# A change to a kernel

A Trainium2 kernel in raw Bass. Each change is traced through the code before it is run; then its result is given, and at the end why.

## The inputs

From the reference program:

~~~python
D_MODEL = 1024
BATCH = 1
SEQ = 256
DEPTH = 2
RET_HEADS = 4
RET_DK = 256
RET_DV = 512
RET_CHUNK = 128
MLA_HEADS = 8
MLA_NOPE = 128
MLA_ROPE = 64
MLA_V = 128
MLA_Q_RANK = 256
MLA_KV_RANK = 256
ATTN_Q_BLOCK = 128
MOBA_HEADS = 16
MOBA_DH = D_MODEL // MOBA_HEADS
MOBA_BLOCK = 256
MOBA_TOPK = 3
MOBA_Q_CHUNK = 32
ROPE_THETA = 10000.0
LN_EPS = 1e-5
RMS_EPS = 1e-6
NEG = -1e30
DN_ALPHA = (2.0 * DEPTH) ** 0.25
DN_BETA = (8.0 * DEPTH) ** -0.25
N_EVEN = (DEPTH + 1) // 2
N_ODD = DEPTH // 2
RET_W = RET_HEADS * RET_DV
MLA_W = MLA_HEADS * MLA_V
MOBA_W = MOBA_HEADS * MOBA_DH
EVEN_SPLITS = (RET_HEADS * RET_DK, RET_HEADS * RET_DK, RET_W, RET_W,
               MLA_Q_RANK, MLA_KV_RANK, MLA_ROPE, MLA_W)
EVEN_IN = sum(EVEN_SPLITS)
ODD_SPLITS = (MOBA_W, MOBA_W, MOBA_W, MOBA_W)
ODD_IN = sum(ODD_SPLITS)
DEPTH_2 = 1
CHUNK = 64
ATT_HEADS = 8
ATT_HEAD_DIM = 64
ATT_WIDTH = ATT_HEADS * ATT_HEAD_DIM
N_PREV_CHUNKS = 8
BAND_CHUNKS = N_PREV_CHUNKS + 1
SSD_CONV = 4
def setup_inputs(seed=0):
    out = dict(first_inputs(seed))
    for name, value in second_inputs(seed + 1).items():
        if name != "x":
            out[name + "_2"] = value
    return out
def setup_inputs(seed=0):
    import zlib
    import numpy as np
    out = dict(_drawn_inputs(seed))
    spreads = {}
    factors = {'q_norm_even': 8.0, 'kv_norm_even': 8.0, 'rel_bias_2': 8.0, 'conv_b_2': 6.454}
    for name, (base, spread) in spreads.items():
        noise = np.random.default_rng([zlib.crc32(name.encode()), seed]).standard_normal(out[name].shape)
        drawn = base * np.exp(spread * noise) if base else spread * noise
        out[name] = __import__('jax').numpy.asarray(drawn.astype(out[name].dtype))
    for name, factor in factors.items():
        out[name] = (out[name] * factor).astype(out[name].dtype)
    return out
~~~

## The kernel

This version passes the check below. Parts that the changes do not touch are left out, as marked.

~~~python
from contextlib import ExitStack
import numpy as np
import concourse.bass as bass
from concourse import mybir
F32 = mybir.dt.float32
F32R = mybir.dt.float32r
I32 = mybir.dt.int32
ALU = mybir.AluOpType
ACT = mybir.ActivationFunctionType
AX = mybir.AxisListType.X
P = 128
S = 256
D = 1024
T = S // P
KD = D // P
NCOL = 512
# ... lines 17 to 21 left out
MLA_HEADS, NOPE, ROPE = 8, 128, 64
MOBA_HEADS, DH = 16, 64
BAND_HEADS = 8
SSD_HEADS, SSD_P, SSD_N, SSD_G = 16, 64, 128, 2
CONV_DIM = 1536
CONV_TILES = CONV_DIM // P
# ... lines 28 to 33 left out
C_ID, C_TRI, C_ONES, C_MASK = 0, 128, 256, 384
C_QN, C_KVN, C_LNG, C_LNB, C_MIX, C_MLP, C_SSDN = 768, 770, 772, 788, 804, 812, 820
C_CONV = 829
C_DT, C_A, C_SKIP = 889, 905, 921
C_END = 937
# ... lines 39 to 45 stand in the diff
REST = 3
# ... lines 47 to 49 left out
def shape_tables():
    i = np.arange(P)
    table = np.zeros((P, C_QN), np.float32)
# ... lines 53 to 68 left out
def angle_table(positions):
    i = np.arange(P)
    table = np.zeros((P, E_END), np.float32)
# ... lines 72 to 75 left out
    table[:, E_FROPE] = np.tile(np.float32(1.0) / np.power(np.float32(10000.0), half), P // (ROPE // 2))
# ... lines 77 to 90 left out
    def __init__(self, chunk, src, nk, k0, cols, order=None, rows=0):
        self.chunk, self.src, self.nk, self.k0, self.cols = chunk, src, nk, k0, cols
# ... lines 93 to 104 left out
class Chunk:
    def __init__(self, number, layout, acts, width, epilogue, **info):
        self.n, self.layout, self.acts, self.width, self.epilogue = number, layout, acts, width, epilogue
# ... lines 108 to 113 stand in the diff
        c = Chunk(len(chunks), layout, acts, width, epilogue, **info)
        chunks.append(c)
        return c
    def rows(ap, k0, nk, c0, cols):
        return ap[k0 * P:(k0 + nk) * P, c0:c0 + cols].rearrange("(k p) n -> p k n", p=P)
    def load(c, ap, k0, nk, c0, cols=NCOL, order=None, acts_k0=None, src=None, width=None):
# ... lines 120 to 128 left out
    def step(*s):
        steps.append(s)
# ... lines 131 to 208 left out
        after = []
# ... lines 210 to 267 left out
    (_, first), (_, second), v_end = steps[at:]
# ... lines 269 to 295 left out
    rows_pieces = {}
# ... lines 297 to 339 left out
    step("mix_rows", rows_pieces["out"])
# ... lines 341 to 347 stand in the diff
    step("mix_end", rows_pieces["dt"].n + 2)
    c_dt = rows_pieces["dt"].chunk
    step("dt_copy", c_dt)
    for n in range(3):
        c = chunk("feat", "x", NCOL, "conv_in", dst=4 * n)
        load(c, w["w_in_2"], 0, 4, SX + n * NCOL)
# ... lines 354 to 359 stand in the diff
        load(c, w["w_in_2"], 4, 4, SX + n * NCOL)
# ... lines 361 to 376 left out
        c.pieces[0].full = True
# ... lines 378 to 394 left out
    def second_out(k0, n, nk=4):
# ... lines 396 to 435 left out
def build(nc, w, out):
    chunks, pieces, steps = plan(w)
# ... lines 438 to 440 left out
        if p and p.chunk.n not in order:
            order[p.chunk.n] = len(order)
    down = [c for c in chunks if c.acts == "ff"]
    turn = 0
    for c in sorted(chunks, key=lambda c: order[c.n]):
        if c in down:
            c.pair, c.turn = 2 + down.index(c), None
        elif c.info.get("aside"):
            c.pair, c.turn = 2, None
        else:
# ... lines 451 to 462 stand in the diff
        def sb(name, shape, dt=F32):
            return ctx.enter_context(nc.sbuf_tensor(name, shape, dt))
        def sem(name):
            return ctx.enter_context(nc.semaphore(name))
        cst = sb("cst", [P, C_END])
# ... lines 468 to 471 left out
        res = sb("res", [P, T, D])
        x_hi = sb("x_hi", [P, KD, S], F32R)
        x_lo = sb("x_lo", [P, KD, S], F32R)
# ... lines 475 to 480 left out
        R3 = sb("R3", [P, 4096])
        tmp = sb("tmp", [P, 2048])
# ... lines 483 to 485 left out
        gated = sb("gated", [P, 2, S])
        half_neg_t = sb("half_neg", [P, 1])
        ssd_c = sb("ssd_c", [P, 10, 2 * SSD_HEADS])
# ... lines 489 to 494 stand in the diff
            pass
        cat2_hi = sb("cat2_hi", [P, 16, S], F32R)
        cat2_lo = sb("cat2_lo", [P, 16, S], F32R)
        zb = sb("zb", [P, 4096])
        acc = ctx.enter_context(nc.psum_tensor("acc", [P, 4, 2, 512], F32))
        aux = acc[:, 2:4].rearrange("p a b n -> p (a b) n")
        ident = cst[:, C_ID:C_ID + P]
        tri = cst[:, C_TRI:C_TRI + P]
        ones = cst[:, C_ONES:C_ONES + P]
        causal = cst[:, C_MASK:C_MASK + 3 * P]
        decay = tmp[:, 0:RET_HEADS * 3 * P].rearrange("p (h n) -> p h n", h=RET_HEADS)
        region = {"R1": R1, "R2": R2, "R3": R3, "zb": zb}
        ln_g_col, ln_b_col = cst[:, C_LNG:C_LNG + 16], cst[:, C_LNB:C_LNB + 16]
# ... lines 508 to 513 stand in the diff
                "cat2": (cat2_hi, cat2_lo), "ff": (cat2_hi, cat2_lo)}
        q_pe = R2[:, 0:1024].rearrange("p (g s) -> p g s", g=4)
        k_pe = R2[:, 1024:1280].rearrange("p (g s) -> p g s", g=1)
        bias = zb[:, 2048:4096].rearrange("p (h n) -> p h n", h=BAND_HEADS)
        conv_in = R2[:, 0:CONV_TILES * (S + 3)].rearrange("p (c s) -> p c s", c=CONV_TILES)
# ... lines 519 to 531 left out
        names = ("tables_landed", "decay_landed", "x_landed", "early_landed", "raw_rest0", "raw_rest1", "warm_ready", "x_lo_last", "gb_landed", "bias_landed",
# ... lines 533 to 539 left out
                 "rows_var", "rows_rstd", "rows_half", "rows_done", "rows_turned", "rows_hi", "rows_lo", "normed_hi", "normed_lo", "pool_own", "dve_own", "act_own", "pe_own",
                 "conv_first", "conv_read", "conv_tanh", "dt_copied", "dt_summed", "dt_exp_in", "dt_exp", "dt_ln_in", "dt_ln", "a_ready", "cum_turned", "cums_ready",
# ... lines 542 to 548 stand in the diff
        block = ctx.enter_context(nc.Block())
# ... lines 550 to 557 left out
            def wait(self):
                self.eng.wait_ge(sems[self.last[0]], self.last[1])
# ... lines 560 to 576 left out
        def weights_of(p):
            def tiles(low, b):
                return [b[:, place(p, k * p.cols, low):place(p, k * p.cols, low) + p.cols] for k in range(p.nk)]
            return [tiles(low, b) for low, b in enumerate(room_of(p))]
# ... lines 581 to 649 left out
        def hi_prep(eng, own, n):
            hi_first(eng, own, n)
            hi_rest(eng, own, n)
# ... lines 653 to 683 left out
        MLA_COPIES = 4 + 1 + 1 + 1 + 4 + 2
        MOBA_COPIES = MLA_COPIES + 6
        late = set()
        for s0, s1, s2 in zip(steps, steps[1:], steps[2:]):
            if s0[0] == "piece" and s1[0] == "mlp_split":
                late |= {s0[1].n - 1, s0[1].n}
        late |= {p.n for p in pieces if p.chunk.acts == "cat" and p.k0 == 20}
        mix_at = [s[0] for s in steps].index("mix_rows")
        v_piece, dt_piece, *_ = [s[1][0] for s in steps[mix_at:] if s[0] == "rows_of"]
        conv_piece = pieces[dt_piece.n + 1]
        waiting = {at for at, (s0, s1) in enumerate(zip(steps, steps[1:])) if s0[0] in ("piece", "rest") and s1[0] in ("scores", "ssd_cb")}
        held = {s0[1].n for s0, s1 in zip(steps, steps[1:]) if s0[0] == "piece" and s1[0] == "mlp_split"}
        TURNS = {("ssd", 0): 0, "mlp": 4}
        Z_READS = max(c.read_count for c in chunks if c.epilogue == "silu_tok")
# ... lines 698 to 719 left out
        by = lambda e, f=None: [c.read_count for c in chunks if c.epilogue == e and (f is None or f(c))]
        GATE_READS = by("silu_feat", lambda c: True)
# ... lines 722 to 728 stand in the diff
                r, width, c0 = i
                if r == "R1" and width == 2048:
                    return R1[:, :].rearrange("p (t n) -> p t n", t=T)[:, :, c0:c0 + NCOL]
                if width == 2048:
                    return region[r][:, :].rearrange("p (t n) -> p t n", t=T)[:, :, c0:c0 + NCOL]
                base = (c0 // 2048) * 2048 if width == 1024 else 2048
                v = region[r][:, base:base + T * width].rearrange("p (t n) -> p t n", t=T)
                return v[:, :, c0 - base:c0 - base + c.width]
            r, c0 = i
            return region[r][:, c0:c0 + 1024].rearrange("p (b n) -> p b n", b=2)
        @block.sync
        def _(sp):
# ... lines 741 to 744 left out
            def swap(c):
                pr, m = rot_products(rot_n[c.n]), 1 if c.width == P else 4
                sp.wait_ge(*due("acc_read_act", c.read_count))
                for q in range(4):
                    sp.dma_start(pr[32 * (q ^ 1):32 * (q ^ 1) + 32, 1, 0:m, :], pr[32 * q:32 * q + 32, 0, 0:m, :]).then_inc(rot_swapped[rot_n[c.n] % 2], 16)
            for p in loading:
# ... lines 751 to 758 left out
                elif n == 3:
                    sp.dma_start(cst[:, :], w["tables"]).then_inc(sems["tables_landed"], 16)
                elif n == 6:
                    sp.dma_start(res[:, :, :], w["x"].rearrange("(t p) n -> p t n", p=P)).then_inc(sems["x_landed"], 16)
# ... lines 763 to 771 left out
                for i, src in enumerate(p.srcs):
                    dst = raw[:, p.slot, i * per:(i + 1) * per]
                    if len(src.shape) == 3:
                        dst = dst.rearrange("p (a b) -> p a b", a=src.shape[1])
                    if n < 2 and i:
                        if n == 0:
                            load_x_T(1)
                        sp.dma_start(dst, src).then_inc(sems[f"raw_rest{n}"], 16)
                        continue
                    sp.dma_start(dst, src).then_inc(raw_landed[p.slot], 16)
            for t in range(T):
                for h in range(2):
# ... lines 784 to 787 left out
                    sp.dma_start(out[t * P:(t + 1) * P, h * NCOL:(h + 1) * NCOL], tmp[:, o:o + NCOL]).then_inc(sems["out_landed"], 16)
            sp.wait_ge(*due("out_landed", 64))
        @block.tensor
        def _(pe):
# ... lines 792 to 823 left out
            def keep_busy(bank, count):
                for _ in range(count):
                    ins = pe.matmul(bank[:, 0:S], ident, cst[:, 0:S], start=True, stop=True)
                own(ins)
# ... lines 828 to 861 left out
            def products_of(p, ks):
                c = p.chunk
                hi, lo = acts[c.acts]
# ... lines 865 to 873 left out
                wh, wl = weights_of(p)
# ... lines 875 to 881 left out
                for k in ks:
# ... lines 883 to 889 left out
                    if c.layout == "tok":
                        for t in range(T):
                            o = acc[:, c.pair, t, 0:p.cols]
                            xh, xl = hi[:, ka, t * P:(t + 1) * P], lo[:, ka, t * P:(t + 1) * P]
# ... lines 894 to 911 left out
            def products_of_tokens(p, t, k0=0, k1=4):
                c = p.chunk
                hi, lo = acts[c.acts]
                wh, wl = weights_of(p)
                o = acc[:, c.pair, t, 0:p.cols]
                for k in range(k0, k1):
# ... lines 918 to 921 left out
                    xh, xl = hi[:, ka, t * P:(t + 1) * P], lo[:, ka, t * P:(t + 1) * P]
# ... lines 923 to 931 left out
            def last_columns(p, h):
                c = p.chunk
                hi, lo = acts[c.acts]
                wh, wl = weights_of(p)
                cs = slice(h * S, (h + 1) * S)
                o = acc[:, down[0].pair, h, 0:S]
                for k in range(p.nk):
                    ka = p.k0 % 16 + k
                    xh, xl = hi[:, ka, P:2 * P], lo[:, ka, P:2 * P]
                    pe.matmul(o, xh, wh[k][:, cs], start=k == 0, stop=False)
                    pe.matmul(o, xh, wl[k][:, cs], start=False, stop=False)
                    ins = pe.matmul(o, xl, wh[k][:, cs], start=False, stop=k == p.nk - 1)
                own(ins, "piece_used" if h else "tokens_used")
# ... lines 945 to 958 stand in the diff
                            for j in range(4):
                                k = 4 * h + j
                                ins = pe.matmul(acc[32 * j:32 * j + 32, c.pair, 0, ts], w_hi[:, p.home, place(p, 0, 0) + 32 * k:place(p, 0, 0) + 32 * k + 32].bitcast(F32), x[:, k, ts].bitcast(F32),
                                                start=(h == 0 and x is hi), stop=(h > 0 and x is lo), skip_group_check=True)
                else:
# ... lines 964 to 972 stand in the diff
                        ins = pe.matmul(o, lo[:, p.k0 + k, ts], wh[k], start=False, stop=stop)
                if t:
# ... lines 975 to 992 stand in the diff
                c = p.chunk
                if t == 0 and p is c.pieces[0]:
                    before = by_turn[c.turn - 2]
                    pe.wait_ge(*due("acc_read_" + before.reader, before.read_count))
# ... lines 997 to 1007 left out
            def mlp_turn(half):
# ... lines 1009 to 1011 left out
                pe.wait_ge(*due("acc_read_dve", SSD_READS[half]))
# ... lines 1013 to 1040 left out
            for s in steps:
# ... lines 1042 to 1052 left out
                elif kind == "turn_rows":
# ... lines 1054 to 1063 stand in the diff
                        pe.wait_ge(*due("rot_ready", 4))
# ... lines 1065 to 1076 left out
                elif kind == "ret_values":
                    h = i
                    pe.wait_ge(*due("ret_decayed", h + 1))
                    pe.wait_ge(*due("acc_read_act", 4))
# ... lines 1081 to 1104 left out
                elif kind == "scores":
# ... lines 1106 to 1108 left out
                    if a == 0:
                        pe.wait_ge(*due("ret_lo", 8))
                        pe.wait_ge(*due("acc_read_act", MLA_COPIES - 4))
                        pe.wait_ge(*due("rope_ready", 2))
                    if a == 4:
                        pe.wait_ge(*due("acc_read_act", MLA_COPIES - 2))
                    if a == 8:
                        pe.wait_ge(*due("rope_ready", 4))
# ... lines 1117 to 1123 stand in the diff
                    blocks = ((0, 0, P), (P, P, S))
# ... lines 1125 to 1157 left out
                elif kind == "values" and i < 8:
# ... lines 1159 to 1162 left out
                    else:
                        pe.wait_ge(*due("acc_read_act", MLA_COPIES))
# ... lines 1165 to 1170 left out
                elif kind == "values" and i % 2:
                    a = i - 1
                    u = UNIT[a]
# ... lines 1174 to 1180 stand in the diff
                        v, h0 = R3[:, 2048:3072].rearrange("p (t n) -> p t n", t=T), a - 24
# ... lines 1182 to 1257 left out
        def _(act):
            own = Own(act, "act_own")
            def turned_hi(t0, gain, hi, signal):
                for b in range(4):
                    act.wait_ge(*due("normed_turned", t0 + b + 1))
                    for f in range(2):
                        k = 2 * b + f
# ... lines 1265 to 1291 stand in the diff
                if kind == "piece":
# ... lines 1293 to 1310 left out
                elif kind == "wide_first":
# ... lines 1312 to 1314 left out
                    own(act.activation(hi, r, ACT.Copy), "wide_first")
                elif kind == "wide_hi":
# ... lines 1317 to 1334 stand in the diff
                    for b in range(2 * i, 2 * i + 2):
# ... lines 1336 to 1354 left out
                    own(act.activation(trig[:, i, :, :], trig[:, i, :, :], ACT.Sin), "trig_ready")
# ... lines 1356 to 1365 stand in the diff
                    elif c.epilogue == "rotate" and rot_n[c.n] >= 4:
                        n = rot_n[c.n]
                        act.wait_ge(*due("piece_used", c.pieces[-1].n + 1))
# ... lines 1369 to 1377 left out
                    elif c.epilogue == "keep_ranks":
                        act.wait_ge(*due("piece_used", c.pieces[-1].n + 1))
# ... lines 1380 to 1392 stand in the diff
                        if m == 2:
# ... lines 1394 to 1399 left out
                    elif c.epilogue == "relu2":
                        n = c.info["dst"]
                        act.wait_ge(*due("piece_used", c.pieces[-1].n + 1))
                        if n:
                            act.wait_ge(*due("acc_read_dve", c.read_count - 1))
                        own(act.activation(tmp[:, 0:1024].rearrange("p (b n) -> p b n", b=2), a2, ACT.Relu), "relu_ready")
                        act.wait_ge(*due("acc_read_dve", c.read_count))
                        if n >= 4:
                            act.wait_ge(*due("piece_used", ff2_used[n - 4]))
# ... lines 1409 to 1441 left out
                elif kind == "gate":
# ... lines 1443 to 1445 left out
                    if u == 8:
                        act.wait_ge(*due("acc_read_dve", Y_READS[0]))
                    if u == 16:
                        act.wait_ge(*due("acc_read_dve", Y_READS[1]))
                    own(act.activation(acts[b][0][:, tile, :], gated[:, u % 2, :], ACT.Copy), "cat_hi_ready")
                elif kind == "final":
                    act.wait_ge(*due("acc_read_dve", FINAL_READS))
# ... lines 1453 to 1498 left out
        def _(dve):
# ... lines 1500 to 1509 left out
            def low_prep(n):
                low_first(n)
                low_rest(n)
# ... lines 1513 to 1563 left out
                own(dve.scalar_tensor_tensor(v, v, DN_ALPHA, acc[:, last_two[m].chunk.pair, t, :], ALU.mult, ALU.add), "acc_read_dve" if t else None)
# ... lines 1565 to 1570 left out
            def first_norm(t):
                dve.wait_ge(*due("gb_landed", 32))
                for h in range(2):
                    o, hs = t * D + h * NCOL, slice(h * NCOL, (h + 1) * NCOL)
# ... lines 1575 to 1582 left out
                own(dve.scalar_tensor_tensor(v, v, DN_ALPHA, acc[:, last_out[m].chunk.pair, t, :], ALU.mult, ALU.add), "acc_read_dve" if t else None)
# ... lines 1584 to 1591 left out
                own(dve.tensor_scalar(stats[:, 36 + t:37 + t], mv[:, 1:2], LN_EPS, None, ALU.add), "mix_var")
# ... lines 1593 to 1597 left out
            def row_normed(t):
                dve.wait_ge(*due("mix_rstd", t + 1))
                for h in range(2):
                    o = t * D + h * NCOL
                    own(dve.scalar_tensor_tensor(res[:, t, h * NCOL:(h + 1) * NCOL], tmp[:, o:o + NCOL], stats[:, 44 + t:45 + t],
                                                 R2[:, D + h * NCOL:D + (h + 1) * NCOL], ALU.mult, ALU.add), "mix_row")
            def row_mean_square(t):
# ... lines 1605 to 1615 stand in the diff
                dve.wait_ge(*due("rows_hi", 2 * t + h + 1))
                o = x_lo[:, 4 * h:4 * h + 4, t * P:(t + 1) * P]
                own(dve.tensor_tensor(o, aux[:, 2 * t + h, :].rearrange("p (k s) -> p k s", k=4),
                                      x_hi[:, 4 * h:4 * h + 4, t * P:(t + 1) * P].bitcast(F32), ALU.subtract), "rows_lo")
            def turned_lo(gain, hi, lo, hi_name, hi_base, signal):
                for b in range(4):
                    dve.wait_ge(*due(hi_name, hi_base + b + 1))
                    for f in range(2):
                        k = 2 * b + f
                        ins = dve.scalar_tensor_tensor(lo[:, k, :], aux[:, b, f * S:(f + 1) * S], gain[:, k:k + 1],
                                                       hi[:, k, :].bitcast(F32), ALU.mult, ALU.subtract)
                    own(ins, signal)
# ... lines 1628 to 1633 stand in the diff
                dve.wait_ge(*due("cb_read", 1))
                own(dve.tensor_tensor(seg[:, i % 2], seg[:, i % 2], cb[:, b, g:g + 1, :].to_broadcast([P, 8, P]), ALU.mult), "m_ready")
            def finish(i):
                b, g = i // 2, i % 2
                dve.wait_ge(*due("y_near", i + 1))
# ... lines 1639 to 1645 stand in the diff
            held_low = None
            for at, s in enumerate(steps):
# ... lines 1648 to 1671 left out
                elif kind == "epi":
                    c = i
                    a2 = acc[:, c.pair, :, :]
                    if c.epilogue == "rotate":
                        n = rot_n[c.n]
                        if n < 4:
                            dve.wait_ge(*due("piece_used", c.pieces[-1].n + 1))
                            dve.wait_ge(*due("trig_ready", c.info["table"] + 1))
# ... lines 1680 to 1690 left out
                    elif c.epilogue.startswith("silu"):
                        dve.wait_ge(*due("piece_used", c.pieces[-1].n + 1))
                        dve.wait_ge(*due("tanh_ready", tanh_n[c.n]))
                        o = epi_dst(c)
                        own(dve.scalar_tensor_tensor(o, o, 1.0, a2, ALU.add, ALU.mult), "acc_read_dve")
                    elif c.pieces[-1].by_tokens:
                        dve.wait_ge(*due("piece_used", c.pieces[-2].n + 1))
# ... lines 1698 to 1707 left out
                        dve.wait_ge(*due("piece_used", len(pieces)))
# ... lines 1709 to 1711 left out
                        own(dve.tensor_tensor_reduce(probs.rearrange("p a n -> p (a n)")[:, D:D + S], v, v, 1.0 / D, stats[:, 42:43], ALU.mult, ALU.add, stats[:, 37:38]),
# ... lines 1713 to 1718 stand in the diff
                        if c.acts == "ff":
                            for t in range(T):
                                own(dve.scalar_tensor_tensor(r[:, t], a2[:, t], mlp_scale[:, t:t + 1], r[:, t], ALU.mult, ALU.add), "acc_read_dve" if t else None)
                        else:
# ... lines 1723 to 1731 stand in the diff
                        n = c.info["dst"]
                        dve.wait_ge(*due("piece_used", c.pieces[-1].n + 1))
# ... lines 1734 to 1761 left out
                elif kind == "rank_spread":
                    dve.wait_ge(*due("ranks_spread", 1))
                    dve.wait_ge(*due("acc_read_act", 5))
# ... lines 1765 to 1829 left out
                elif kind == "gate":
# ... lines 1831 to 1836 left out
                    if u < 16:
                        g = R1[:, u * S:(u + 1) * S] if u < 8 else R1[:, 2048 + (u - 8) * S:2048 + (u - 7) * S]
                        if u == 0 or u == 8:
                            dve.wait_ge(*due("acc_read_dve", GATE_READS[u // 8]))
                        if u == 8 + 4:
                            dve.wait_ge(*due("acc_read_dve", GATE_READS[2]))
# ... lines 1843 to 1852 left out
                elif kind == "first_rows":
# ... lines 1854 to 1863 left out
                    dve.wait_ge(*due("piece_used", last_two[0].n + 1))
# ... lines 1865 to 1868 left out
                    dve.wait_ge(*due("piece_used", last_two[1].n + 1))
# ... lines 1870 to 1878 left out
                elif kind == "wide_first":
                    dve.wait_ge(*due("scores_ready", MLA_HEADS + MOBA_HEADS))
                    dve.wait_ge(*due("wide_first", 1))
# ... lines 1882 to 1888 left out
                elif kind == "mix_rows":
                    last_out = i
                    dve.wait_ge(*due("rows_done", 2))
                    dve.wait_ge(*due("mix_used", 1))
                    row_add(0, 0)
                    row_part(0, 0)
                    dve.wait_ge(*due("mix_used", 2))
# ... lines 1896 to 1898 left out
                    row_centred(0)
# ... lines 1900 to 1918 stand in the diff
                    own(dve.tensor_scalar(conv_c[:, :, :], conv_c[:, :, :], 0.5, None, ALU.mult), "pad_ready")
                    dve.wait_ge(*due("bias_landed", 16 * BAND_HEADS))
# ... lines 1921 to 1926 stand in the diff
                    else:
# ... lines 1928 to 1963 left out
                elif kind == "dt_copy":
                    dve.wait_ge(*due("piece_used", i.pieces[-1].n + 1))
# ... lines 1966 to 2058 left out
        def _(pool):
# ... lines 2060 to 2067 left out
            def low_prep(n):
                low_first(n)
                low_rest(n)
# ... lines 2071 to 2080 left out
            pool.dma_start(tmp[:, 0:RET_HEADS * 3 * P], w["decay"]).then_inc(sems["decay_landed"], 16)
            def gains(l):
                pool.dma_start(R2[:, 0:1024], w["ln_g"][l:l + 1].to_broadcast([P, D])).then_inc(sems["gb_landed"], 16)
                pool.dma_start(R2[:, 1024:2048], w["ln_b"][l:l + 1].to_broadcast([P, D])).then_inc(sems["gb_landed"], 16)
            for s in steps:
# ... lines 2086 to 2093 left out
                elif kind == "epi" and i.epilogue == "rotate":
# ... lines 2095 to 2097 left out
                    if n < 4:
                        pool.wait_ge(*due("acc_read_dve", c.read_count))
# ... lines 2100 to 2103 left out
                    pool.wait_ge(*due("acc_read_act", c.read_count))
# ... lines 2105 to 2131 left out
                elif kind == "mix_rows":
                    for t in range(T):
                        pool.wait_ge(*due("mix_var", t + 1))
                        inverse_root(stats[:, 44 + t:45 + t], stats[:, 36 + t:37 + t], "mix_rstd")
                        pool.wait_ge(*due("mix_mean", t + 1))
                        inverse_root(stats[:, 46 + t:47 + t], stats[:, 42 + t:43 + t], "mix_r")
                elif kind == "mlp_split":
                    if i:
                        pool.wait_ge(*due("normed_turned", 8))
                        pool.dma_start(R2[:, 0:1024], w["norm_final_w_2"].to_broadcast([P, D])).then_inc(sems["gb_landed"], 16)
# ... lines 2142 to 2147 left out
                elif kind == "low" and i == 8:
                    pool.wait_ge(*due("acc_read_dve", Y_READS[0]))
                    table = w["rel_bias_2"]
# ... lines 2151 to 2156 left out
                elif kind == "final":
# ... lines 2158 to 2160 left out
                    pool.wait_ge(*due("acc_read_dve", FINAL_READS))
# ... lines 2162 to 2198 left out
~~~

## The check

Each version is built for the chip and then run in the instruction-level simulator with its race detector on. The run must end, and the outputs must be finite and agree with the reference within bounds. A version can fail by a data race, a semaphore race, a deadlock, NaN or inf, wrong values, a read of memory that it has not written, or a refusal by the build. The simulator fills memory that was never written with NaN and refuses most reads of bytes that still belong to an earlier tile.

## Change 1, to the kernel above

~~~diff
--- before.py
+++ after.py
@@ -39,7 +39,7 @@
 E_FRET, E_FROPE, E_SIGN, E_END = 256, 257, 258, 259
 RAW_SLOTS = 3
 WARM = 9
-BUSY_MIX = (5, 1)
+BUSY_MIX = 4
 LAG = 3
 HALF = 1024
 SLACK = 128
@@ -108,6 +108,7 @@
         self.info = info
         self.pieces = []
         self.banks = None
+        self.scaled = False
 def plan(w):
     chunks, pieces, steps = [], [], []
     def chunk(layout, acts, width, epilogue, **info):
@@ -341,7 +342,6 @@
     step("mix_turn", 0)
     step("rows_of", (rows_pieces["v"], 0, 0, 8))
     step("mix_turn", 1)
-    step("rows_of", (rows_pieces["dt"], 0, 0, 8))
     step("rows_of", (rows_pieces["v"], 1, 0, 8))
     step("epi", rows_pieces["v"].chunk)
     step("rows_of", (rows_pieces["dt"], 1, 0, 8))
@@ -354,6 +354,7 @@
         if n:
             step("conv", 2 * (n - 1))
         else:
+            step("mix_spread", 0)
             step("dt_sum", c_dt)
             step("epi", c_dt)
             step("softplus", 0)
@@ -451,12 +452,15 @@
             c.pair, c.turn = turn % 2, turn
             turn += 1
     by_turn = {c.turn: c for c in chunks if c.turn is not None}
-    READER = {"keep_ranks": "act", "copy_tok": "act", "copy_feat": "act", "conv_in": "act", "copy_dt": "dve"}
+    after_mix = min(c.n for c in chunks if c.epilogue == "copy_dt") - 1
+    for c in chunks:
+        c.scaled = c.acts == "x" and c.n >= after_mix and c.epilogue != "relu2"
+    READER = {"keep_ranks": "act", "copy_tok": "act", "copy_feat": "act", "conv_in": "dve", "copy_dt": "dve"}
     reads = {"act": 0, "dve": 0}
     for s in steps:
         if s[0] == "epi":
             c = s[1]
-            c.reader = "act" if c.info.get("table") == 1 else READER.get(c.epilogue, "dve")
+            c.reader = "act" if c.info.get("table") == 1 else "dve" if c.scaled and c.layout == "feat" else READER.get(c.epilogue, "dve")
             reads[c.reader] += 1
             c.read_count = reads[c.reader]
     with ExitStack() as ctx:
@@ -489,6 +493,7 @@
         dt_sel = sb("dt_sel", [P, SSD_HEADS])
         conv_c = cst[:, C_CONV:C_CONV + 60].rearrange("p (a k) -> p a k", a=5)
         stats = sb("stats", [P, 64])
+        r_row = sb("r_row", [P, S])[:, :]
         soft = sb("soft", [P, PROBS, 2, 2])
         sb("cat_gap", [P, 208])
         with nc.sbuf_tensor("cat_hi", [P, 24, S], F32R) as cat_hi, nc.sbuf_tensor("cat_lo", [P, 24, S], F32R) as cat_lo:
@@ -508,6 +513,8 @@
         mix_col, mlp_col = cst[:, C_MIX:C_MIX + 8], cst[:, C_MLP:C_MLP + 8]
         ssdn_col = cst[:, C_SSDN:C_SSDN + 8]
         half_neg = half_neg_t[:, 0:1]
+        mix_r = stats[:, 46:48]
+        half_r = stats[:, 56:58]
         x_T = R1[:, 2048:4096].rearrange("p (k s) -> p k s", k=KD)
         early = probs.rearrange("p a n -> p (a n)")[:, 2 * 3 * P:]
         acts = {"x": (x_hi, x_lo), "ranks": (cat_hi[:, 20:24], cat_lo[:, 20:24]), "cat": (cat_hi, cat_lo),
@@ -542,7 +549,7 @@
                  "seg_rows", "seg_exp", "m_ready", "silu_ready", "far_ready", "far_read", "cb_ready", "cb_read", "xs_turned", "xs_read", "y_near",
                  "y_far_ready", "y_read", "edge_ready", "edge_exp", "y_gated", "y_sq", "y_rstd", "relu_ready", "ff_hi", "ff_lo",
                  "tokens_used", "tokens_summed", "last_squared", "gain_ready", "first_scaled", "half_ready", "cols_set", "pad_ready", "final_ready",
-                 "wide_first", "mix_used", "mix_var", "mix_rstd", "mix_row", "mix_squared", "mix_mean", "mix_r", "mix_scaled", "mix_turned", "mix_hi", "mix_lo")
+                 "wide_first", "mix_used", "mix_var", "mix_rstd", "mix_row", "mix_squared", "mix_mean", "mix_r", "mix_diag", "mix_spread", "mix_half", "row_scale", "mix_turned", "mix_hi", "mix_lo")
         sems = {n: sem(n) for n in names}
         def due(name, value):
             return sems[name], value
@@ -722,7 +729,7 @@
         GATE_READS = [GATE_READS[1], GATE_READS[2], GATE_READS[3]]
         SSD_READS = by("add", lambda c: c.acts == "cat2")
         FINAL_READS = min(by("add", lambda c: c.acts == "ff"))
-        CONV_READS = by("conv_in")
+        QK_READS = max(by("copy_feat", lambda c: c.scaled))
         def epi_dst(c):
             i = c.info["dst"]
             if c.layout == "tok":
@@ -945,14 +952,17 @@
             def rows_of(p, t, k0, k1):
                 c = p.chunk
                 hi, lo = acts[c.acts]
-                if p is c.pieces[0] and t == 0:
+                if p is c.pieces[0] and (t == 0 or p is dt_piece):
                     before = by_turn[c.turn - 2]
                     pe.wait_ge(*due("acc_read_" + before.reader, before.read_count))
                 if c.acts == "cat2":
                     heads_ready(c, p.k0 + k0, p.k0 + k1)
                 pe.wait_ge(*due("hi_ready", p.n + 1))
                 pe.wait_ge(*due("lo_ready", n_dve[p.n]))
-                ts = slice(t * P, (t + 1) * P)
+                ts = slice(0, S) if p is dt_piece else slice(t * P, (t + 1) * P)
+                if p is v_piece:
+                    v_rows(p, t)
+                    return
                 if p.order == "beside":
                     for h in range(2):
                         for x in (hi, lo):
@@ -964,9 +974,6 @@
                     wh, wl = weights_of(p)
                     o = acc[:, c.pair, t, 0:p.cols]
                     for k in range(k0, k1):
-                        if c.acts == "x" and k % 2 == 0:
-                            pe.wait_ge(*due("mix_hi", 4 * t + k // 2 + 1))
-                            pe.wait_ge(*due("mix_lo", 4 * t + k // 2 + 1))
                         start, stop = p is c.pieces[0] and k == 0, p is c.pieces[-1] and k == p.nk - 1
                         pe.matmul(o, hi[:, p.k0 + k, ts], wh[k], start=start, stop=False)
                         pe.matmul(o, hi[:, p.k0 + k, ts], wl[k], start=False, stop=False)
@@ -975,18 +982,40 @@
                     own(ins, "piece_used")
                 elif k1 == p.nk and p is c.pieces[-1] and c.acts == "cat2":
                     own(ins, "mix_used")
+            def v_rows(p, t):
+                hi, lo = acts[p.chunk.acts]
+                wh, wl = weights_of(p)
+                def high(u, b):
+                    pe.wait_ge(*due("mix_hi", 4 * u + b + 1))
+                    for k in (2 * b, 2 * b + 1):
+                        xh, o = hi[:, k, u * P:(u + 1) * P], acc[:, p.chunk.pair, u, 0:p.cols]
+                        pe.matmul(o, xh, wh[k], start=k == 0, stop=False)
+                        pe.matmul(o, xh, wl[k], start=False, stop=False)
+                def low(u, b):
+                    pe.wait_ge(*due("mix_lo", 4 * u + b + 1))
+                    for k in (2 * b, 2 * b + 1):
+                        xl, o = lo[:, k, u * P:(u + 1) * P], acc[:, p.chunk.pair, u, 0:p.cols]
+                        ins = pe.matmul(o, xl, wh[k], start=False, stop=k == p.nk - 1)
+                    return ins
+                if t == 0:
+                    for b in range(4):
+                        high(0, b)
+                    return
+                for b in range(4):
+                    low(0, b)
+                    high(1, b)
+                for b in range(4):
+                    ins = low(1, b)
+                own(ins, "piece_used")
             def mix_turn(t):
                 if t:
-                    pe.wait_ge(*due("mix_lo", 4))
-                    keep_busy(acc[:, v_piece.chunk.pair, 1, :], BUSY_MIX[1])
-                rows = tmp[:, t * D:(t + 1) * D]
+                    keep_busy(acc[:, v_piece.chunk.pair, 1, :], BUSY_MIX)
                 for h in range(2):
-                    pe.wait_ge(*due("mix_scaled", 2 * t + h + 1))
+                    pe.wait_ge(*due("mix_row", 2 * t + h + 1))
                     for k in range(4 * h, 4 * h + 4):
-                        ins = pe.transpose(aux[:, k // 2, (k % 2) * P:(k % 2 + 1) * P], rows[:, k * P:(k + 1) * P], ident)
+                        ins = pe.transpose(aux[:, 2 * t + h, (k % 4) * P:(k % 4 + 1) * P], res[:, t, k * P:(k + 1) * P], ident)
                         if k % 2:
                             own(ins, "mix_turned")
-                pe.wait_ge(*due("acc_read_dve", by_turn[v_piece.chunk.turn - 2].read_count))
                 if t:
                     state["x"] += 1
             def part(p, t, k0, k1):
@@ -1054,10 +1083,11 @@
                     turn_rows(*i)
                 elif kind == "rows_of":
                     rows_of(*i)
-                elif kind == "mix_rows":
-                    keep_busy(aux[:, 3, :], BUSY_MIX[0])
                 elif kind == "mix_turn":
                     mix_turn(i)
+                elif kind == "mix_spread":
+                    pe.wait_ge(*due("mix_diag", 1))
+                    own(pe.matmul(aux[:, 3, 0:S], ones, gated[:, 1, :], start=True, stop=True), "mix_spread")
                 elif kind == "ret_scores":
                     h = i
                     if h == 0:
@@ -1117,7 +1147,7 @@
                     if a == 16:
                         pe.wait_ge(*due("rope_ready", 6))
                     if a == 24:
-                        pe.wait_ge(*due("acc_read_act", MOBA_COPIES + 1 + 3 + 2))
+                        pe.wait_ge(*due("acc_read_dve", QK_READS))
                         pe.wait_ge(*due("normed_lo", 4))
                     if a:
                         pe.wait_ge(*due("negmax_ready", a))
@@ -1174,7 +1204,7 @@
                     pe.wait_ge(*due("turned_copied", a + 2))
                     pe.wait_ge(*due("out_read", u))
                     if a % 8 == 0:
-                        pe.wait_ge(*due("acc_read_act", MLA_COPIES + 3 * (a // 8) if a < 24 else MOBA_COPIES + 1 + 3 + 2 + 1))
+                        pe.wait_ge(*due("acc_read_act", MLA_COPIES + 3 * (a // 8) if a < 24 else MOBA_COPIES + 1 + 1))
                     if a < 24:
                         v, h0 = R1[:, 0:2048].rearrange("p (t n) -> p t n", t=T), a - 8
                     else:
@@ -1265,27 +1295,21 @@
                         ins = act.activation(hi[:, k, :], aux[:, b, f * S:(f + 1) * S], ACT.Copy, scale=gain[:, k:k + 1])
                     own(ins, signal)
             scratch = probs.rearrange("p a n -> p (a n)")[:, 0:D]
-            def row_squares(t):
-                for h in range(2):
-                    act.wait_ge(*due("mix_row", 2 * t + h + 1))
-                    if t and h == 0:
-                        act.wait_ge(*due("mix_squared", 2))
-                    hs = slice(h * NCOL, (h + 1) * NCOL)
-                    own(act.activation(scratch[:, hs], res[:, t, hs], ACT.Square, scale=D ** -0.5, accum_out=stats[:, 38 + 2 * t + h:39 + 2 * t + h]),
-                        "mix_squared")
+            def row_squares(t, h):
+                act.wait_ge(*due("mix_row", 2 * t + h + 1))
+                if t and h == 0:
+                    act.wait_ge(*due("mix_squared", 2))
+                hs = slice(h * NCOL, (h + 1) * NCOL)
+                own(act.activation(scratch[:, hs], res[:, t, hs], ACT.Square, scale=D ** -0.5, accum_out=stats[:, 38 + 2 * t + h:39 + 2 * t + h]),
+                    "mix_squared")
             def last_squares(t, c0, c1, at):
                 own(act.activation(scratch[:, 0:c1 - c0], res[:, t, c0:c1], ACT.Square, scale=D ** -0.5, accum_out=stats[:, at:at + 1]), "last_squared")
                 own.wait()
-            def row_scaled(t):
-                act.wait_ge(*due("mix_r", t + 1))
-                for h in range(2):
-                    hs = slice(h * NCOL, (h + 1) * NCOL)
-                    own(act.activation(tmp[:, t * D + h * NCOL:t * D + (h + 1) * NCOL], res[:, t, hs], ACT.Copy, scale=stats[:, 46 + t:47 + t]), "mix_scaled")
             def row_hi(t):
                 for b in range(4):
                     act.wait_ge(*due("mix_turned", 4 * t + b + 1))
                     for k in range(2 * b, 2 * b + 2):
-                        ins = act.activation(x_hi[:, k, t * P:(t + 1) * P], aux[:, b, (k % 2) * P:(k % 2 + 1) * P], ACT.Copy, scale=mix_col[:, k:k + 1])
+                        ins = act.activation(x_hi[:, k, t * P:(t + 1) * P], aux[:, 2 * t + k // 4, (k % 4) * P:(k % 4 + 1) * P], ACT.Copy, scale=mix_col[:, k:k + 1])
                     own(ins, "mix_hi")
             for s in steps:
                 kind, i = s
@@ -1317,18 +1341,21 @@
                     (r, hi, _), = split_views(i, 4, 8)
                     own(act.activation(hi, r, ACT.Copy), "hi_ready")
                 elif kind == "mix_rows":
-                    row_squares(0)
-                    hi_prep(act, own, dt_piece.n)
-                    row_scaled(0)
+                    row_squares(0, 0)
                 elif kind == "mix_turn":
                     row_hi(i)
                     if i == 0:
+                        row_squares(0, 1)
+                        hi_prep(act, own, dt_piece.n)
                         hi_first(act, own, conv_piece.n)
-                        row_squares(1)
-                        row_scaled(1)
                     else:
+                        row_squares(1, 0)
+                        row_squares(1, 1)
                         hi_rest(act, own, conv_piece.n)
                         hi_first(act, own, conv_piece.n + 1)
+                elif kind == "mix_spread":
+                    act.wait_ge(*due("mix_spread", 1))
+                    own(act.activation(r_row, aux[:, 3, 0:S], ACT.Copy), "row_scale")
                 elif kind == "mix_end":
                     hi_rest(act, own, i)
                 elif kind == "mlp_split":
@@ -1356,10 +1383,21 @@
                 elif kind == "epi":
                     c = i
                     a2 = acc[:, c.pair, :, 0:c.width] if c.layout == "tok" else acc[:, c.pair, :, :]
-                    if c.epilogue in ("copy_tok", "copy_feat"):
+                    if c.scaled and c.epilogue == "copy_tok":
                         act.wait_ge(*due("piece_used", c.pieces[-1].n + 1))
-                        scale = DH ** -0.5 if c.acts == "x" and c.info["dst"] == ("R3", 0) else 1.0
-                        own(act.activation(epi_dst(c), a2, ACT.Copy, scale=scale), "acc_read_act")
+                        act.wait_ge(*due("mix_r", T))
+                        for t in range(T):
+                            ins = act.activation(epi_dst(c)[:, t], a2[:, t], ACT.Copy, scale=mix_r[:, t:t + 1])
+                        own(ins, "acc_read_act")
+                    elif c.scaled and c.epilogue == "silu_tok":
+                        act.wait_ge(*due("piece_used", c.pieces[-1].n + 1))
+                        act.wait_ge(*due("mix_half", 1))
+                        for t in range(T):
+                            ins = act.activation(epi_dst(c)[:, t], a2[:, t], ACT.Tanh, scale=half_r[:, t:t + 1])
+                        own(ins, "tanh_ready")
+                    elif c.epilogue in ("copy_tok", "copy_feat") and not c.scaled:
+                        act.wait_ge(*due("piece_used", c.pieces[-1].n + 1))
+                        own(act.activation(epi_dst(c), a2, ACT.Copy), "acc_read_act")
                     elif c.epilogue.startswith("silu"):
                         act.wait_ge(*due("piece_used", c.pieces[-1].n + 1))
                         own(act.activation(epi_dst(c), a2, ACT.Tanh, scale=0.5), "tanh_ready")
@@ -1380,13 +1418,8 @@
                         own(act.activation(R3[:, 0:1024].rearrange("p (b n) -> p b n", b=2), a2, ACT.Square), "squares_ready")
                         own(act.activation(R3[:, 2048:3072].rearrange("p (b n) -> p b n", b=2), a2, ACT.Copy), "acc_read_act")
                     elif c.epilogue == "conv_in":
-                        act.wait_ge(*due("piece_used", c.pieces[-1].n + 1))
                         act.wait_ge(*due("pad_ready", 1))
-                        for b in range(2):
-                            f = c.info["dst"] + 2 * b
-                            ins = act.activation(conv_in[:, f:f + 2, 3:], a2[:, b, :].rearrange("p (f s) -> p f s", f=2), ACT.Copy)
-                        own(ins, "acc_read_act")
-                        own.wait()
+                        act.wait_ge(*due("acc_read_dve", c.read_count))
                         m = c.info["dst"] // 4
                         if m < 2:
                             act.wait_ge(*due("mix_lo", 8))
@@ -1605,11 +1638,11 @@
                 dve.wait_ge(*due("mix_squared", 2 * t + 2))
                 own(dve.scalar_tensor_tensor(stats[:, 42 + t:43 + t], stats[:, 38 + 2 * t:39 + 2 * t], LN_EPS, stats[:, 39 + 2 * t:40 + 2 * t], ALU.add, ALU.add),
                     "mix_mean")
-            def row_lo(t, b0, b1):
-                for b in range(b0, b1):
+            def row_lo(t):
+                for b in range(4):
                     dve.wait_ge(*due("mix_hi", 4 * t + b + 1))
                     for k in range(2 * b, 2 * b + 2):
-                        ins = dve.scalar_tensor_tensor(x_lo[:, k, t * P:(t + 1) * P], aux[:, b, (k % 2) * P:(k % 2 + 1) * P], mix_col[:, k:k + 1],
+                        ins = dve.scalar_tensor_tensor(x_lo[:, k, t * P:(t + 1) * P], aux[:, 2 * t + k // 4, (k % 4) * P:(k % 4 + 1) * P], mix_col[:, k:k + 1],
                                                        x_hi[:, k, t * P:(t + 1) * P].bitcast(F32), ALU.mult, ALU.subtract)
                     own(ins, "mix_lo")
             def rows_lo(t, h):
@@ -1628,6 +1661,8 @@
             def last_add(t, c0, c1, bank, signal=None):
                 v = res[:, t, c0:c1]
                 own(dve.scalar_tensor_tensor(v, bank, mlp_scale[:, t:t + 1], v, ALU.mult, ALU.add), signal)
+            def rows_scale(n):
+                return r_row.rearrange("p (a s) -> p a s", a=1).to_broadcast([P, n, S])
             def masked(i):
                 b, g = i // 2, i % 2
                 dve.wait_ge(*due("seg_exp", i + 1))
@@ -1639,7 +1674,7 @@
                 y = y_ssd[:, b, 8 * g:8 * g + 8, :].rearrange("p h n -> p (h n)")
                 own(dve.tensor_tensor(y, y, aux[:, 2 + g, :], ALU.add), "y_read")
                 own.wait()
-                own(dve.tensor_tensor(y, y, zb[:, i * 512:(i + 1) * 512], ALU.mult))
+                own(dve.scalar_tensor_tensor(y, y, mix_r[:, b:b + 1], zb[:, i * 512:(i + 1) * 512], ALU.mult, ALU.mult))
                 own.wait()
                 own(dve.bn_stats(stats[:, 8 + 6 * i:14 + 6 * i], y))
             own(dve.memset(gated[:, :, :], 0.0), "warm_ready")
@@ -1713,6 +1748,21 @@
                             "var_ready")
                     elif c.epilogue == "residual":
                         continue
+                    elif c.epilogue == "conv_in":
+                        dve.wait_ge(*due("piece_used", c.pieces[-1].n + 1))
+                        dve.wait_ge(*due("row_scale", 1))
+                        for b in range(2):
+                            f = c.info["dst"] + 2 * b
+                            ins = dve.tensor_tensor(conv_in[:, f:f + 2, 3:], a2[:, b, :].rearrange("p (f s) -> p f s", f=2), rows_scale(2), ALU.mult)
+                            if b == 0:
+                                own(ins)
+                        own(ins, "acc_read_dve")
+                    elif c.scaled and c.epilogue == "copy_feat":
+                        dve.wait_ge(*due("piece_used", c.pieces[-1].n + 1))
+                        scale = DH ** -0.5 if c.info["dst"] == ("R3", 0) else 1.0
+                        dst = R3[:, c.info["dst"][1]:c.info["dst"][1] + 1024]
+                        own(dve.scalar_tensor_tensor(dst.rearrange("p (f s) -> p f s", f=4), a2.rearrange("p b (f s) -> p (b f) s", f=2), scale, rows_scale(4),
+                                                     ALU.mult, ALU.mult), "acc_read_dve")
                     elif c.epilogue in ("residual", "add"):
                         dve.wait_ge(*due("piece_used", c.pieces[-1].n + 1))
                         r = res[:, :, c.info["n"] * NCOL:(c.info["n"] + 1) * NCOL]
@@ -1723,9 +1773,12 @@
                             own(dve.scalar_tensor_tensor(r, r, 1.0, a2, ALU.mult, ALU.add), "acc_read_dve")
                     elif c.epilogue == "copy_dt":
                         dve.wait_ge(*due("dt_summed", 1))
-                        v = ssd_c[:, 0, :].rearrange("p (t n) -> p t n", t=T)
-                        own(dve.tensor_tensor(v, a2[:, 1, 0:32].rearrange("p (t n) -> p t n", t=T), cst[:, C_DT:C_DT + 16].rearrange("p (a n) -> p a n", a=1).to_broadcast([P, T, 16]),
-                                          ALU.add), "acc_read_dve")
+                        for t in range(T):
+                            hs = slice(t * SSD_HEADS, (t + 1) * SSD_HEADS)
+                            ins = dve.scalar_tensor_tensor(ssd_c[:, 0, hs], a2[:, 1, hs], mix_r[:, t:t + 1], cst[:, C_DT:C_DT + 16], ALU.mult, ALU.add)
+                            if t == 0:
+                                own(ins)
+                        own(ins, "acc_read_dve")
                         dve.wait_ge(*due("acc_read_dve", c.read_count))
                         own(dve.scalar_tensor_tensor(ssd_c[:, 3, :], ssd_c[:, 0, :], -1.0, ssd_c[:, 0, :], ALU.mult, ALU.min), "dt_exp_in")
                     elif c.epilogue == "relu2":
@@ -1900,19 +1953,18 @@
                     row_normed(0)
                     dve.wait_ge(*due("piece_used", last_out[0].n + 1))
                     row_add(0, 1)
-                    row_mean_square(0)
                     row_part(0, 1)
                     dve.wait_ge(*due("piece_used", last_out[1].n + 1))
                     row_add(1, 1)
                     row_part(1, 1)
                     row_moments(1)
                     row_centred(1)
-                    row_lo(0, 0, 2)
                     row_normed(1)
-                    row_lo(0, 2, 4)
+                    row_lo(0)
+                    row_mean_square(0)
+                    row_lo(1)
+                    low_prep(dt_piece.n)
                     row_mean_square(1)
-                    low_prep(dt_piece.n)
-                    row_lo(1, 0, 4)
                     low_prep(conv_piece.n)
                     own(dve.memset(conv_in[:, :, 0:3], 0.0))
                     own(dve.tensor_reduce(dt_sel[:, :], ident.rearrange("p (g h) -> p h g", h=SSD_HEADS), AX, ALU.add))
@@ -1921,6 +1973,12 @@
                     own(dve.memset(bias[0:64, :, 0:64], NEG), "half_ready")
                 elif kind == "mix_end":
                     low_prep(i)
+                elif kind == "mix_spread":
+                    dve.wait_ge(*due("mix_r", T))
+                    for t in range(T):
+                        ins = dve.tensor_scalar(gated[:, 1, t * P:(t + 1) * P], ident, mix_r[:, t:t + 1], None, ALU.mult)
+                    own(ins, "mix_diag")
+                    own(dve.tensor_scalar(half_r, mix_r, 0.5, None, ALU.mult), "mix_half")
                 elif kind == "mlp_split":
                     if i == 0:
                         low_prep(last_piece + 1)
~~~

### Trace

1. The diff, hunk by hunk.
- `BUSY_MIX` becomes 4. `Chunk.scaled` is new.
- Plan: the early `rows_of(dt, 0)` goes, and a `mix_spread` step comes before `dt_sum`.
- Readers: conv_in and scaled feature chunks move from act to dve, which changes the read counts.
- Buffers: `r_row` [128,256] is added, with views `mix_r` = stats[46:48] and `half_r` = stats[56:58].
- Semaphores: mix_scaled is replaced by mix_diag, mix_spread, mix_half and row_scale. `CONV_READS` becomes `QK_READS`.
- PE: `rows_of`, `v_rows`, `mix_turn` (aux bank `2*t+h`), the spread matmul, and the attention waits.
- ACT: `row_squares(t, h)`, `row_hi`, the scaled epilogues, and conv_in now waiting on DVE.
- DVE: `row_lo`, `rows_scale`, `finish`, the conv_in, copy_feat and copy_dt epilogues, the order of calls in mix_rows, and mix_spread.
- The Pool queue is not in the diff.

2. Algebra of the moved scale. x_hi and x_lo now hold res times mix_col, without r. Copy_tok multiplies by `mix_r[:, t:t+1]`. Silu_tok uses tanh of `half_r` times the sum, DVE forms (tanh+1)*a without r, and `finish` multiplies by `mix_r[:, b:b+1]`, with b the token tile. Copy_dt applies mix_r before the bias. Feature chunks use `r_row`. The set agrees: `c.n >= after_mix and c.epilogue != "relu2"`.

3. `r_row`: DVE waits mix_r 2 and writes diag(r) into gated[:,1]. PE waits mix_diag 1 and multiplies by `ones` into aux bank 3, so each partition receives r along 256 columns. ACT waits mix_spread 1 and copies; DVE readers wait row_scale 1. Every written byte has an ordered reader. Aux bank 3 was last read by `row_lo(1)`, earlier on the DVE queue than mix_diag. That closes.

4. The dt product. `ts = slice(0, S)` gives 256 columns in each 32-partition quadrant, and k = 4h+j covers 0..7. The start flag falls on h=0, x=hi in each quadrant, so `first_mm` clears its own quadrant only. The previous-reader wait is kept through `(t == 0 or p is dt_piece)`. The mix_hi and mix_lo counts of 8 were waited by `v_rows(p, 1)` earlier on PE. This closes.

5. `v_rows`. At t=0 the high parts of u=0 wait mix_hi 1..4. At t=1 low(0,b) waits mix_lo 1..4, high(1,b) waits mix_hi 5..8, and low(1,b) waits mix_lo 5..8. The two token tiles use different banks of the pair. `keep_busy` writes bank (pair, 1) before high(1,0) restarts it. No accumulation is lost.

6. Attention counts. Three conv_in and two copy_feat chunks leave act; the values wait falls from +1+3+2+1 to +1+1, a drop of five. The chunk behind the last +1 is in left-out lines, but the subtraction agrees with the moved readers. `QK_READS` is computed from the reader counts.

7. Transposes into aux. Does a signal still mean a finished bank? `aux[:, 2 * t + h, (k % 4) * P:...]` puts four transposes in one bank, yet `if k % 2: own(ins, "mix_turned")` signals after two. ACT's `row_hi(0)`, b=0, waits mix_turned 1 and reads bank 0, columns 0..255, while PE may still write k=2,3 into bank 0. The Trainium skill's PSUM page says TensorE writing and ScalarE reading one bank × quadrant at once is a collision even at disjoint columns. The same holds between ACT at b=1 and DVE's `row_lo` at b=0. Before, `aux[:, k // 2, ...]` gave each signal its own bank. This is a possible bank conflict, dependent on timing.

8. The DVE order in mix_rows, against Pool. The new DVE sequence after `row_normed(0)` is: row_add(0,1), row_part(0,1), row_add(1,1), row_part(1,1), row_moments(1), row_centred(1), `row_normed(1)`, `row_lo(0)`, `row_mean_square(0)`. Formerly `row_mean_square(0)` stood right after `row_add(0, 1)`.
Pool runs, per t: `wait_ge(*due("mix_var", t + 1))`, inverse_root to "mix_rstd", `wait_ge(*due("mix_mean", t + 1))`, inverse_root to "mix_r".
By hand: Pool t=0 takes mix_var 1 and gives mix_rstd 1. DVE `row_normed(0)` passes and gives mix_row 1 and 2. Pool now stands at mix_mean ≥ 1.
DVE goes on through the moments of t=1 and may raise mix_var to 2, but Pool cannot look at it yet. DVE reaches `row_normed(1)`, whose first line is `dve.wait_ge(*due("mix_rstd", t + 1))`, so mix_rstd ≥ 2.

9. Can either wait be met otherwise? mix_rstd 2 comes only from Pool at t=1, after mix_mean 1. The body of inverse_root is left out; the per-tile waits t+1 take one increment per call. mix_mean is raised only in `row_mean_square`, whose first call now stands behind `row_normed(1)` on the same in-order DVE queue. Pool waits for DVE and DVE waits for Pool, whatever the timing.
Does the mean need anything late that would justify the move? `row_mean_square(0)` waits mix_squared 2, from ACT's `row_squares(0, 1)` now after `row_hi(0)`; that needs only mix_row 2 and mix_turned 4, both reached. The input is available, and only the DVE position blocks it.

10. What else stops? PE in `mix_turn(1)` waits mix_row 3, which `row_normed(1)` would give. ACT waits mix_turned 5. Neither frees Pool. Output is never reached.

11. Remaining places. The conv_in epilogue writes R2 from column 3 of each row, while pads 0:3 are memset earlier on DVE; ACT waits acc_read_dve with `c.read_count` before reading. The copy_feat source and destination both split into four rows of 256. `half_r` at stats 56..57 lies outside the printed ranges; other uses may be in left-out lines. These places add no fault on the printed lines.

12. Weighing. The bank sharing of step 7 depends on overlap and comes slightly earlier in time. The cycle of steps 8 and 9 is certain on every schedule: DVE at mix_rstd ≥ 2, Pool at mix_mean ≥ 1. The forecast is a deadlock, with a PSUM conflict as the lesser alternative.

Verdict before the run: it deadlocks (chance of passing: 3 in 100).

### Result

The version failed with a data race.

~~~text
PsumBankConflict: PSUM bank conflict (core 0): Activation READ(acc) and the earlier PE WRITE(acc) both use PSUM bank 4, partitions 0-31, and nothing orders them: the earlier instruction is PE instruction #2562 and engine Activation is only synchronized with PE instructions through #2560.
Prior Instruction I-3841 :  PE Matmult out=[dt.float32@acc_set+2432:[[4096, 128], [1, 128]]] in=[dt.float32@cst_set:[[937, 128], [1, 128]], dt.float32@res_set+384:[[2048, 128], [1, 128]]] start_tensor_calc=True stop_tensor_calc=True is_transpose=True tile_size=(128, 128) tile_position=(0, 0)  update:S[mix_turned]++1
Current Instruction I-7088 : ACT Activation wait:S[mix_turned]>=1 out=[dt.float32r@x_hi_set:[[2048, 128], [1, 128]]] in=[dt.float32@acc_set+2048:[[4096, 128], [1, 128]], 0, dt.float32@cst_set+804:[[937, 128], [1, 1]], 0] func=ActivationFunctionType.Copy 
~~~

## Trying a fix

Step 7 found this: ACT reads bank 4 at `mix_turned` 1, synchronized through PE #2560, while PE #2562 still writes it. `row_hi` and `row_lo` need whole-bank waits. The wait cycle of steps 8 and 9 stands too; Pool must issue both `mix_rstd` roots before waiting for `mix_mean`.

~~~diff
--- before.py
+++ after.py
@@ -1308,5 +1308,5 @@
             def row_hi(t):
                 for b in range(4):
-                    act.wait_ge(*due("mix_turned", 4 * t + b + 1))
+                    act.wait_ge(*due("mix_turned", 4 * t + 2 * (b // 2) + 2))
                     for k in range(2 * b, 2 * b + 2):
                         ins = act.activation(x_hi[:, k, t * P:(t + 1) * P], aux[:, 2 * t + k // 4, (k % 4) * P:(k % 4 + 1) * P], ACT.Copy, scale=mix_col[:, k:k + 1])
@@ -1641,5 +1641,5 @@
             def row_lo(t):
                 for b in range(4):
-                    dve.wait_ge(*due("mix_hi", 4 * t + b + 1))
+                    dve.wait_ge(*due("mix_hi", 4 * t + 2 * (b // 2) + 2))
                     for k in range(2 * b, 2 * b + 2):
                         ins = dve.scalar_tensor_tensor(x_lo[:, k, t * P:(t + 1) * P], aux[:, 2 * t + k // 4, (k % 4) * P:(k % 4 + 1) * P], mix_col[:, k:k + 1],
@@ -2192,4 +2192,5 @@
                         pool.wait_ge(*due("mix_var", t + 1))
                         inverse_root(stats[:, 44 + t:45 + t], stats[:, 36 + t:37 + t], "mix_rstd")
+                    for t in range(T):
                         pool.wait_ge(*due("mix_mean", t + 1))
                         inverse_root(stats[:, 46 + t:47 + t], stats[:, 42 + t:43 + t], "mix_r")
~~~

For each tile the waits become 2, 2, 4, 4, so ACT enters a bank after its four transposes and DVE after ACT's four reads. No count changes. Pool gives `mix_rstd` 2 from `mix_var` 2 alone, so `row_normed(1)` passes and both means follow. The left-out body of `inverse_root` likely tolerates the new order. The main risk is a hidden fault in the reuse of `gated` or aux bank 3 around `mix_spread`, or in left-out lines. Chance of passing: 72 in 100.

The patched version failed with a data race.

~~~text
RaceCondition: Single-core race (core 0)
READ(raw) without proper synchronization with prior op WRITE(raw) that updates raw_landed1 to 448, but this READ only waited on raw_landed1 >= 432. The prior op is SDMA packets on HWDGE queue of SP (qSPDynamicHW) engines 0,1,2,3,4,5,6,7,8,9,10,11,12,13,14,15 (#113 on engine 0).
Prior Instruction I-385 :  SP DMACopy wait:S[lo_ready_pool]>=5 out=[dt.float32@raw_set+2048:[[6144, 128], [16, 8], [1, 16]]] in=[dt.float32@in_w_in_2_set+4096:[[4112, 128], [526336, 8], [1, 16]]] queue=qSPDynamicHW mode=Copy oob_is_err=True cce_op=AluOpType.bypass single_packet=False ant_dge_precooked=True  update:S[raw_landed1]+=16
Current Instruction I-7103 : ACT Activation wait:S[piece_used]>=51 out=[dt.float32r@v_hi_set:[[2048, 128], [1, 2048]]] in=[dt.float32@raw_set+2048:[[6144, 128], [1, 2048]], 0, 1, 0] func=ActivationFunctionType.Copy  update:S[hi_ready]++1
~~~

### A second try, on top of the first

The bank conflict no longer shows; another fault that it hid now does. Counted from I-7088 with waits, I-7103 is likely the copy in `hi_prep(act, own, dt_piece.n)`. It reads 2048 raw columns after `raw_landed1` 432, whereas I-385, the load of the 8 by 16 dt weights, raises it to 448. So `dt_piece` is not dt. Its line unpacks the first two `rows_of` pieces after `mix_rows`. They were v, dt, v, dt; the change dropped `rows_of(dt, 0)`, leaving v, v, dt. Thus `dt_piece` is v, prepared again from a slot already reloaded, and `conv_piece`, the next piece, is likely dt. The tests `p is dt_piece` also miss dt. The unpacking must take the third entry; that also mends `conv_piece` and every use.

~~~diff
--- before.py
+++ after.py
@@ -697,5 +697,5 @@
         late |= {p.n for p in pieces if p.chunk.acts == "cat" and p.k0 == 20}
         mix_at = [s[0] for s in steps].index("mix_rows")
-        v_piece, dt_piece, *_ = [s[1][0] for s in steps[mix_at:] if s[0] == "rows_of"]
+        v_piece, _, dt_piece, *_ = [s[1][0] for s in steps[mix_at:] if s[0] == "rows_of"]
         conv_piece = pieces[dt_piece.n + 1]
         waiting = {at for at, (s0, s1) in enumerate(zip(steps, steps[1:])) if s0[0] in ("piece", "rest") and s1[0] in ("scores", "ssd_cb")}
~~~

The list is v, v, dt, so the third entry is dt. ACT and DVE then prepare dt and the two conv pieces in load order, and `rows_of` gives dt its 256 columns and its wait for the previous reader. No semaphore total is altered by hand. The whole-bank waits and the Pool order stay. The run stopped before `mix_spread`, so reuse of `gated`, aux bank 3 or left-out lines may still hide a fault. Chance of passing: 70 in 100.

The patched version passed the check.

The passing run confirms the whole-bank waits, the Pool split and the new unpacking together. No run tested the Pool split alone, and the patched version was not run on a chip. The patch cures the faults and gives up copies from a half-filled bank. "Pool must issue both `mix_rstd` roots" is too strong: `row_mean_square(0)` before `row_normed(1)` would also break the cycle. The second cause's "likely" readings rest on left-out lines.

## Why change 1 failed

The deciding rule is stated by the message and by the Trainium skill's PSUM page: engines must be ordered per bank and quadrant, even at disjoint columns. Before the change, `aux[:, k // 2, ...]` gave each signal of a token tile its own bank. By that page the fault is real on a chip if the accesses overlap: it does not arbitrate, it raises `PSUM_COLLISION`, and colliding reads mostly get wrong data. The overlap on a chip was not run.

The second fault has its own rule. A wait on a landing semaphore does not cover a load later than those it counts, and a raw slot holds a piece's weights only until the next load into it. A piece chosen by position in the step list must still be the intended piece after the plan changes. The old list, v, dt, v, dt, had protected that line.

The trace in hindsight. Step 7 had the exact pair. Its "dependent on timing" holds for the overlap on a chip, but not for the check, which reports missing order. Step 12 went wrong in carrying that over to the check and ranking the race below the cycle. The first copy of `row_hi(0)` needs only `mix_row` 1 and `mix_turned` 1, which come before DVE blocks at `row_normed(1)`, so the race is met first.

The Pool cycle of steps 8 and 9 follows from the printed waits, though no run shows it. The patched version splits the Pool loop in two and does not have it.

Step 4 was false. In the failing version the real dt piece fails `p is dt_piece`, so it gets `slice(P, 2 * P)` and skips its previous-reader wait. No step visited the unpacking line, although it was in the printed code. The second run met it first through a raw slot, so the effect of the wrong slice was not seen. The patched version binds the third entry.

To carry over. When several transposes are packed into one PSUM bank, check that the reader's wait covers the last write to each quadrant of the bank that it reads, and that two reading engines are ordered there. The signals may stay as they are, as they do in the patch. Rank such a missing order by the first unordered access, before any block further down the queues, and recheck positional unpackings of a step list that loses an entry.
